# A change to a kernel

A Trainium2 kernel in Tile. Each change is traced through the code before it is run; then its result is given, and at the end why.

## The inputs

From the reference program:

~~~python
D_MODEL = 1024
BATCH = 1
SEQ = 512
DEPTH = 2
HEAD_DIM = 64
HEADS_A = 8
VDIM_A = 2 * HEAD_DIM
WIDTH_A = HEADS_A * VDIM_A
DILATED_GROUPS = ((128, 1), (512, 4), (2048, 16))
N_GROUPS_B = 3
HEADS_PER_GROUP_B = 4
HEADS_B = N_GROUPS_B * HEADS_PER_GROUP_B
WIDTH_B = HEADS_PER_GROUP_B * HEAD_DIM
D_FF = 4 * D_MODEL
ROPE_THETA = 500000.0
ROT_FRACTION = 4
Q_BLOCK = 128
EPS = 1e-6
NEG_INF = -1e30
Q_A_COLS = HEADS_A * 2 * HEAD_DIM
K_A_COLS = HEADS_A * 2 * HEAD_DIM
V_A_COLS = HEADS_A * VDIM_A
QKV_B_COLS = HEADS_B * HEAD_DIM
GATE_COLS = 2 * D_MODEL
IN_COLS = Q_A_COLS + K_A_COLS + V_A_COLS + 3 * QKV_B_COLS + GATE_COLS
IN_SPLITS = (
    Q_A_COLS,
    Q_A_COLS + K_A_COLS,
    Q_A_COLS + K_A_COLS + V_A_COLS,
    Q_A_COLS + K_A_COLS + V_A_COLS + QKV_B_COLS,
    Q_A_COLS + K_A_COLS + V_A_COLS + 2 * QKV_B_COLS,
    Q_A_COLS + K_A_COLS + V_A_COLS + 3 * QKV_B_COLS,
)
kernel_name = "hybrid_diffattn_dilated_encoder"
def setup_inputs(seed: int = 0) -> dict:
    key = jax.random.key(seed)
    ks = jax.random.split(key, 20)
    D = D_MODEL
    nrm = lambda k, shape, s: jax.random.normal(k, shape, jnp.float32) * s
    x = nrm(ks[0], (BATCH, SEQ, D), 1.0)
    c = nrm(ks[1], (BATCH, D), 1.0)
    offsets = jax.random.randint(ks[2], (BATCH, 1), 0, 1024, dtype=jnp.int32)
    positions = (jnp.arange(SEQ, dtype=jnp.int32)[None, :] + offsets).astype(jnp.int32)
    return {
        "x": x,
        "c": c,
        "positions": positions,
        "ada_w": nrm(ks[3], (DEPTH, D, 6 * D), D ** -0.5),
        "ada_b": nrm(ks[4], (DEPTH, 6 * D), 0.02),
        "norm_mix_g": 1.0 + nrm(ks[5], (DEPTH, D), 0.02),
        "norm_mlp_g": 1.0 + nrm(ks[6], (DEPTH, D), 0.02),
        "w_in": nrm(ks[7], (DEPTH, D, IN_COLS), D ** -0.5),
        "qk_gain_a": 1.0 + nrm(ks[8], (DEPTH, 2, HEAD_DIM), 0.02),
        "lambda_a": nrm(ks[9], (DEPTH, 4, HEAD_DIM), 0.1),
        "subln_g_a": 1.0 + nrm(ks[10], (DEPTH, VDIM_A), 0.02),
        "qk_gain_b": 1.0 + nrm(ks[11], (DEPTH, 2, HEAD_DIM), 0.02),
        "w_branch_a": nrm(ks[12], (DEPTH, WIDTH_A, D), WIDTH_A ** -0.5),
        "w_branch_b": nrm(ks[13], (DEPTH, WIDTH_B, D), WIDTH_B ** -0.5),
        "gate_bias": nrm(ks[14], (DEPTH, GATE_COLS), 0.02),
        "w_out": nrm(ks[15], (DEPTH, D, D), D ** -0.5),
        "w_mlp_up": nrm(ks[16], (DEPTH, D, D_FF), D ** -0.5),
        "w_mlp_down": nrm(ks[17], (DEPTH, D_FF, D), D_FF ** -0.5),
    }
def setup_inputs(seed=0):
    import zlib
    import numpy as np
    out = dict(_drawn_inputs(seed))
    spreads = {}
    factors = {'norm_mix_g': 8.0,
     'norm_mlp_g': 2.74,
     'qk_gain_a': 8.0,
     'lambda_a': 8.0,
     'subln_g_a': 8.0,
     'qk_gain_b': 8.0,
     'gate_bias': 8.0}
    for name, (base, spread) in spreads.items():
        noise = np.random.default_rng([zlib.crc32(name.encode()), seed]).standard_normal(out[name].shape)
        drawn = base * np.exp(spread * noise) if base else spread * noise
        out[name] = __import__('jax').numpy.asarray(drawn.astype(out[name].dtype))
    for name, factor in factors.items():
        out[name] = (out[name] * factor).astype(out[name].dtype)
    return out
~~~

## The kernel

This version passes the check below.

~~~python
import math
from contextlib import ExitStack
import numpy as np
import concourse.bass as bass
import concourse.tile as tile
from concourse import mybir
from concourse._compat import with_exitstack
F32 = mybir.dt.float32
R32 = mybir.dt.float32r
BF = mybir.dt.bfloat16
I32 = mybir.dt.int32
AF = mybir.ActivationFunctionType
OP = mybir.AluOpType
AX = mybir.AxisListType
DEPTH = 2
D = 1024
NT = 4
KT = 8
HEADS = 8
NFF = 32
FCH = 4
EPS = 1e-6
NEG = -1e30
ROT = 16
THETA = 500000.0
NB_Q = 14
def _pi_parts():
    two_pi = 2.0 * math.pi
    c1 = round(two_pi * 2.0 ** 8) / 2.0 ** 8
    c2 = round((two_pi - c1) * 2.0 ** 19) / 2.0 ** 19
    c3 = two_pi - c1 - c2
    return c1, c2, c3
@with_exitstack
def trunk(ctx, tc, x, c, pos, cols, rows, ada_w, w_qkv, w_gate, w_ba, w_bb, w_out, w_up, w_down, out):
    nc = tc.nc
    pool = lambda name, bufs=1, space=bass.MemoryType.SB: ctx.enter_context(
        tc.tile_pool(name=name, bufs=bufs, space=space))
    PS = bass.MemoryType.PSUM
    consts = pool("consts")
    smallp = pool("small", 24)
    msp = pool("ms", 4)
    bigp = pool("big", 24)
    rawp = pool("raw", 4)
    wp = pool("w", 5)
    halfp = pool("half", 10)
    pp = pool("p", 2)
    sp = pool("scr", 2)
    accp = pool("acc", 2, PS)
    ssp = pool("ss", 3, PS)
    tpp = pool("tp", 2, PS)
    pvp = pool("pv", 1, PS)
    dram = pool("dram", 1, bass.MemoryType.DRAM)
    def nosync(after, before):
        tc.add_manual_dep(after.ins, before.ins.name,
                          mybir.DependencyInfo(mybir.DependencyClass.NoSync,
                                               mybir.DependencyReason.DATA), reason="order")
    small = lambda shape, name: smallp.tile(shape, F32, name=name, tag="s")
    ordered = {"on": False}
    floor = [None]
    class Ordered:
        def __init__(self, eng):
            self.eng, self.last = eng, None
        def __getattr__(self, name):
            f = getattr(self.eng, name)
            def call(*a, **k):
                ins = f(*a, **k)
                if ordered["on"] and self.last is not None:
                    nosync(ins, self.last)
                self.last = ins
                return ins
            return call
    T_, V_, S_, G_ = Ordered(nc.tensor), Ordered(nc.vector), Ordered(nc.scalar), Ordered(nc.gpsimd)
    E_ = Ordered(nc.sync)
    matmul = T_.matmul
    transpose = T_.transpose
    big = lambda shape, dt, name: bigp.tile(shape, dt, name=name, tag="big")
    turns = [0]
    def acc(wide=True):
        turns[0] += 1
        if wide and turns[0] % 5 >= 2:
            return ssp.tile([128, 512], F32, name="acc", tag="s")
        return accp.tile([128, 512], F32, name="acc", tag="acc")
    tps = lambda: tpp.tile([128, 4, 128], F32, name="tp", tag="tp")
    cbc = consts.tile([128, D], F32, name="cbc")
    crow = rawp.tile([128, D], F32, name="crow", tag="raw")[0:1]
    E_.dma_start(crow, c)
    post = consts.tile([128, NT], I32, name="post")
    nc.scalar.dma_start(post, pos)
    colt = consts.tile([128, DEPTH, 81], F32, name="colt")
    nc.scalar.dma_start(colt, cols)
    gains = consts.tile([128, DEPTH, 2, 2, 64], F32, name="gains")
    adab = [colt[:, l, 0:48] for l in range(DEPTH)]
    gnorm = {(l, m): colt[:, l, 48 + 8 * m:56 + 8 * m] for l in range(DEPTH) for m in range(2)}
    gb = [colt[:, l, 64:80] for l in range(DEPTH)]
    modT = [consts.tile([128, 48], F32, name=f"modT{l}") for l in range(DEPTH)]
    sg = consts.tile([128, DEPTH], F32, name="sg")
    nlam = consts.tile([128, DEPTH], F32, name="nlam")
    ii = sp.tile([128, 128], F32, name="ii", tag="y")
    G_.iota(ii, pattern=[[-1, 128]], base=0, channel_multiplier=1, allow_small_or_imprecise_dtypes=True)
    identr = consts.tile([128, 128], R32, name="identr")
    V_.tensor_scalar(identr, ii, 0.0, None, op0=OP.is_equal)
    ident = identr.bitcast(F32)
    ones = sp.tile([1, 128], F32, name="ones", tag="y")
    V_.memset(ones, 1.0)
    half_neg = consts.tile([128, 8], F32, name="half_neg")
    V_.memset(half_neg, -0.5)
    sqs = [consts.tile([128, 4, 65], F32, name=f"sq{i}") for i in range(2)]
    for sq in sqs:
        V_.memset(sq[:, :, 64:65], EPS)
    sqn = [0]
    xr = {}
    def load_x(t, src):
        xt = big([128, D], F32, "xt")
        E_.dma_start(xt, src[t])
        return xt
    def ada(l, j, far=False, pool_=False):
        raw = big([128, D], F32, "raw") if far else rawp.tile([128, D], F32, name="raw", tag="raw")
        E_.dma_start(raw, ada_w[l, j])
        m, bias = modT[l][:, j:j + 1], adab[l][:, j:j + 1]
        def add():
            S_.activation(raw, raw, AF.Copy, accum_out=m)
            V_.tensor_add(m, m, bias)
        if pool_:
            G_.tensor_mul(raw, raw, cbc)
            return add
        else:
            ins = V_.tensor_tensor_reduce(raw, raw, cbc, 1.0, bias, OP.mult, OP.add, m)
            if floor[0] is not None:
                nosync(ins, floor[0])
    lam_init = [0.8 - 0.6 * math.exp(-0.3 * l) for l in range(DEPTH)]
    def lambdas():
        lamt = sp.tile([128, DEPTH, 2, 2, 64], F32, name="lamt", tag="f512", bufs=6)
        E_.dma_start(lamt, bass.AP(tensor=rows.tensor, offset=rows.offset + 512, ap=[[0, 128], [1, 512]]))
        for l in range(DEPTH):
            d2 = small([128, 2], "d2")
            lj = sp.tile([128, 2, 64], F32, name="lj", tag="y")
            V_.tensor_mul(lj, lamt[:, l, :, 0], lamt[:, l, :, 1])
            V_.reduce_sum(d2, lj, axis=AX.X)
            e2 = small([128, 2], "e2")
            S_.activation(e2, d2, AF.Exp)
            V_.tensor_sub(nlam[:, l:l + 1], e2[:, 1:2], e2[:, 0:1])
            V_.tensor_scalar(nlam[:, l:l + 1], nlam[:, l:l + 1], -lam_init[l], None, op0=OP.add)
            V_.tensor_scalar(sg[:, l:l + 1], colt[:, l, 80:81], 1.0 - lam_init[l], None, op0=OP.mult)
    magic = 1.5 * 2.0 ** 23
    sn = consts.tile([128, NT, 8], F32, name="sn")
    cs = consts.tile([128, NT, 8], F32, name="cs")
    nsn = consts.tile([128, NT, 8], F32, name="nsn")
    def angles():
        posf = small([128, NT], "posf")
        V_.tensor_copy(posf, post)
        inv_freq = (THETA ** (-np.arange(0, ROT, 2) / ROT)).astype(np.float32)
        kt4 = sp.tile([128, 4, NT, 8], F32, name="kt4", tag="y")
        kk, ka, kb, ang = (kt4[:, i] for i in range(4))
        for i in range(8):
            V_.tensor_scalar(ang[:, :, i], posf, float(inv_freq[i]), None, op0=OP.mult)
        V_.tensor_scalar(kk, ang, 1.0 / (2.0 * math.pi), magic, op0=OP.mult, op1=OP.add)
        V_.tensor_scalar(kk, kk, -magic, None, op0=OP.add)
        V_.tensor_scalar(ka, kk, 1.0 / 2048.0, magic, op0=OP.mult, op1=OP.add)
        V_.tensor_scalar(ka, ka, -magic, 2048.0, op0=OP.add, op1=OP.mult)
        V_.tensor_sub(kb, kk, ka)
        for cp in _pi_parts():
            for kx in (ka, kb):
                V_.scalar_tensor_tensor(ang, kx, -float(cp), ang, op0=OP.mult, op1=OP.add)
        lim = 3.1415925
        V_.tensor_scalar(ang, ang, lim, -lim, op0=OP.min, op1=OP.max)
        V_.scalar_tensor_tensor(kk, ang, -1.0, ang, op0=OP.mult, op1=OP.min)
        V_.tensor_scalar(kk, kk, math.pi / 2.0, None, op0=OP.add)
        def sines():
            S_.activation(sn, ang, AF.Sin)
            S_.activation(cs, kk, AF.Sin)
            V_.tensor_scalar(nsn, sn, -1.0, None, op0=OP.mult)
        return sines
    GT = consts.tile([128, NT, 4, 64], F32, name="GT")
    ST = consts.tile([128, NT, 2, 4, 16], F32, name="ST")
    def tables(l):
        g = gains[:, l]
        G_.tensor_scalar(g[:, :, 0], g[:, :, 0], 0.125, None, op0=OP.mult)
        g4 = g.rearrange("p a b d -> p (a b) d")
        G_.tensor_copy(GT, g4[:, None].to_broadcast([128, NT, 4, 64]))
        for hf in range(2):
            G_.tensor_mul(
                GT[:, :, :, 8 * hf:8 * hf + 8],
                g4[:, None, :, 8 * hf:8 * hf + 8].to_broadcast([128, NT, 4, 8]),
                cs[:, :, None].to_broadcast([128, NT, 4, 8]))
            for ab in range(2):
                for qk in range(2):
                    G_.tensor_mul(
                        ST[:, :, ab, 2 * qk:2 * qk + 2, 8 * hf:8 * hf + 8],
                        g[:, ab, qk, 8 - 8 * hf:16 - 8 * hf][:, None, None].to_broadcast([128, NT, 2, 8]),
                        (nsn, sn)[hf][:, :, None].to_broadcast([128, NT, 2, 8]))
    mask0 = consts.tile([128, 7, 128], BF, name="mask0")
    mask12 = consts.tile([128, 2, 128], BF, name="mask12")
    def masks():
        ii = sp.tile([128, 128], F32, name="ii", tag="y")
        G_.iota(ii, pattern=[[-1, 128]], base=0, channel_multiplier=1, allow_small_or_imprecise_dtypes=True)
        mf = pp.tile([128, 7, 128], F32, name="mf", tag="p")
        G_.iota(mf, pattern=[[-1, 7], [-4, 128]], base=3, channel_multiplier=4,
                allow_small_or_imprecise_dtypes=True)
        V_.scalar_tensor_tensor(mf, mf, -1.0, mf, op0=OP.mult, op1=OP.max)
        V_.tensor_scalar(mask0, mf, 64.0, NEG, op0=OP.is_gt, op1=OP.mult)
        V_.scalar_tensor_tensor(mf[:, 0], ii, -1.0, ii, op0=OP.mult, op1=OP.max)
        V_.tensor_scalar(mask12[:, 0], mf[:, 0], 64.0, NEG, op0=OP.is_gt, op1=OP.mult)
        V_.tensor_scalar(mf[:, 1], ii, 0.25, magic, op0=OP.mult, op1=OP.add)
        V_.tensor_scalar(mf[:, 1], mf[:, 1], -magic, -4.0, op0=OP.add, op1=OP.mult)
        V_.tensor_add(mf[:, 1], mf[:, 1], ii)
        V_.tensor_scalar(mf[:, 1], mf[:, 1], 0.0, -1.0, op0=OP.is_equal, op1=OP.add)
        V_.tensor_scalar(mask12[:, 1], mf[:, 1], -NEG, None, op0=OP.mult)
    def split_w(src, n=1024, scale=None, eng=None, spare=False):
        raw = rawp.tile([128, 1024], F32, name="raw", tag="raw")
        E_.dma_start(raw[:, :n], src)
        if spare:
            hi, lo = (big([128, 1024], R32, n_) for n_ in ("wh", "wl"))
        else:
            hi, lo = (wp.tile([128, 1024], R32, name=n_, tag=n_) for n_ in ("wh", "wl"))
        if scale is None:
            S_.activation(hi[:, :n], raw[:, :n], AF.Copy)
            (eng or V_).tensor_sub(lo[:, :n], raw[:, :n], hi[:, :n].bitcast(F32))
        else:
            S_.activation(hi[:, :n], raw[:, :n], AF.Copy, scale=scale)
            V_.scalar_tensor_tensor(lo[:, :n], raw[:, :n], scale, hi[:, :n].bitcast(F32),
                                           op0=OP.mult, op1=OP.subtract)
        return hi, lo
    def mm3(o, sh, sl, mh, ml, start, stop):
        matmul(o, sh, mh, start=start, stop=False)
        matmul(o, sh, ml, start=False, stop=False)
        matmul(o, sl, mh, start=False, stop=stop)
    def rsq(o, ms):
        G_.tensor_scalar(ms[:, 0:1], ms[:, 0:1], ms[:, 1:2], EPS, op0=OP.add, op1=OP.add)
        G_.tensor_tensor(o, ms[:, 0:1], half_neg[:, :1], op=OP.pow)
    def square(xt, ms, hf):
        junk = sp.tile([128, 512], BF, name="junk", tag="f512", bufs=6)
        S_.activation(junk, xt[:, 512 * hf:512 * hf + 512], AF.Square, scale=1.0 / 32.0, accum_out=ms[:, hf:hf + 1])
    def norm(l, m, t, xt, ms, aT, pairs):
        st = {}
        def scale():
            st["rs"] = small([128, 1], "rs")
            square(xt, ms, 1)
            rsq(st["rs"], ms)
        def scaled():
            st["n"] = big([128, D], F32, "n")
            V_.tensor_scalar(st["n"], xt, st["rs"], None, op0=OP.mult)
        def turn(qs=range(2)):
            n = st["n"]
            bT = modT[l][:, 24 * m:24 * m + 8]
            cols_ = slice(128 * t, 128 * t + 128)
            for q in qs:
                tp = tps()
                for k in range(4):
                    transpose(tp[:, k], n[:, (4 * q + k) * 128:(4 * q + k + 1) * 128], ident)
                h32 = sp.tile([128, 4, 128], F32, name="h32", tag="f512", bufs=6)
                for k in range(4):
                    kt = 4 * q + k
                    S_.activation(h32[:, k], tp[:, k], AF.Identity, scale=aT[:, kt:kt + 1], bias=bT[:, kt:kt + 1])
                for i in range(2):
                    HI.tensor_copy(pairs[2 * q + i][0][:, :, cols_], h32[:, 2 * i:2 * i + 2])
                for i in range(2):
                    hi, lo = pairs[2 * q + i]
                    V_.tensor_sub(lo[:, :, cols_], h32[:, 2 * i:2 * i + 2], hi[:, :, cols_].bitcast(F32))
        return scale, scaled, turn
    def order(on):
        ordered["on"] = on
        if on:
            for e in (T_, V_, S_, G_, E_):
                e.last = None
        else:
            floor[0] = V_.last
    def affine(l, m):
        aT = small([128, KT], "aT")
        sc = modT[l][:, 24 * m + 8:24 * m + 16]
        V_.scalar_tensor_tensor(aT, sc, 1.0, gnorm[l, m], op0=OP.add, op1=OP.mult)
        return aT
    def grow(l, m):
        g = pp.tile([128, D], F32, name="grow", tag="p")
        before = T_.last
        for q in range(2):
            tp = tps()
            for k in range(4):
                j = 24 * m + 16 + 4 * q + k
                ins = transpose(tp[:, k], modT[l][:, j:j + 1].to_broadcast([128, 128]), ident)
                if before is not None:
                    nosync(ins, before)
            S_.activation(g[:, 512 * q:512 * q + 512], tp.rearrange("p a b -> p (a b)"), AF.Copy)
        return g
    def qkv(l, p, ab, hT):
        w, kv, sts = [], [], []
        def outer(kt):
            if kt == 0:
                begin()
                for t in range(NT):
                    pool_, tag = ((ssp, "s"), (ssp, "s"), (ssp, "s"), (pvp, "pv"))[t]
                    sts[t]["ps"] = pool_.tile([128, 512], F32, name="acc", tag=tag)
            wh, wl = w[kt // 2]
            cw = slice(384 * (kt % 2), 384 * (kt % 2) + 384)
            for t in range(NT):
                tk = slice(128 * t, 128 * t + 128)
                mm3(sts[t]["ps"][:, :384], hT[kt][0][:, tk], hT[kt][1][:, tk], wh[:, cw], wl[:, cw],
                    kt == 0, kt == KT - 1)
        def load(i, spare=False):
            w.append(split_w(w_qkv[l, p, i], 768, spare=spare))
        def begin():
            kv.extend([big([128, 2, 512], R32, "q2"), big([128, 2, 512], R32, "k2"),
                       halfp.tile([128, 512], R32, name="kl", tag="half"),
                       halfp.tile([128, NT, 128], F32, name="v", tag="half")])
        def slot(t):
            st = {}
            sts.append(st)
            tk = slice(128 * t, 128 * t + 128)
            def part(k0, k1, f=None):
                if k0 == 0:
                    if t == 0:
                        begin()
                    st["ps"] = acc(False)
                for kt in range(k0, k1):
                    wh, wl = w[kt // 2]
                    cw = slice(384 * (kt % 2), 384 * (kt % 2) + 384)
                    mm3(st["ps"][:, :384], hT[kt][0][:, tk], hT[kt][1][:, tk], wh[:, cw], wl[:, cw],
                        kt == 0, kt == KT - 1)
                if k1 == KT and f is not None:
                    f(st["ps"][:, 384:512])
            def post1():
                ps, v = st["ps"], kv[3]
                ps4 = ps[:, :256].rearrange("p (a d) -> p a d", d=64)
                sq = sqs[sqn[0] % 2]
                sqn[0] += 1
                S_.activation(sq[:, :, :64], ps4, AF.Square, scale=0.125)
                S_.activation(v[:, t], ps[:, 256:384], AF.Copy)
                ms = small([128, 4], "ms4")
                rs = small([128, 4], "rs4")
                V_.reduce_sum(ms, sq, axis=AX.X)
                G_.tensor_tensor(rs, ms, half_neg[:, :4], op=OP.pow)
                y = st["y"] = sp.tile([128, 4, 64], F32, name="y", tag="y")
                g = GT[:, t, 2 * ab:2 * ab + 2][:, :, None].to_broadcast([128, 2, 2, 64])
                V_.tensor_mul(y.rearrange("p (a b) d -> p a b d", b=2),
                              ps4.rearrange("p (a b) d -> p a b d", b=2), g)
                sw = sp.tile([128, 4, 2, 8], F32, name="sw")
                V_.tensor_mul(sw, ps4[:, :, :16].rearrange("p a (h d) -> p a h d", h=2)[:, :, ::-1],
                              ST[:, t, ab].rearrange("p a (h d) -> p a h d", h=2))
                V_.tensor_add(y[:, :, :16], y[:, :, :16], sw.rearrange("p a h d -> p a (h d)"))
                G_.tensor_mul(y, y, rs[:, :, None].to_broadcast([128, 4, 64]))
            def post2():
                y = st["y"]
                T = sp.tile([128, 12, 64], R32, name="T", tag="T", bufs=3)
                S_.activation(T[:, 0:10:3], y, AF.Copy)
                V_.tensor_copy(T[:, 5:9:3], y[:, 2:4])
                V_.tensor_sub(T[:, 1:3], y[:, 0:2], T[:, 0:4:3].bitcast(F32))
                V_.tensor_sub(T[:, 10:12], y[:, 2:4], T[:, 6:10:3].bitcast(F32))
                st["T"] = T.rearrange("p a d -> p (a d)")
            def turn():
                q2, k2, kl, _ = kv
                T = st["T"]
                tp = tps()
                for i, a in enumerate((0, 128, 320, 512)):
                    transpose(tp[:, i].bitcast(R32), T[:, a:a + 128], identr)
                S_.activation(q2[:, :, tk], tp[:, 0:2], AF.Copy)
                S_.activation(k2[:, :, tk], tp[:, 2:4], AF.Copy)
            def turn_kl(o):
                transpose(o.bitcast(R32), st["T"][:, 640:768], identr)
                V_.tensor_copy(kv[2][:, tk], o)
            return {"bank": lambda: st["ps"],
                    "parts": [lambda f: part(0, 3), lambda f: part(3, 6), lambda f: part(6, 8, f)],
                    "turn": turn, "kl": turn_kl, "post1": post1, "post2": post2}
        return {"kv": kv, "load": load, "outer": outer, "slots": [slot(t) for t in range(NT)]}
    last_exp = [None]
    def scores(o, c, qt, kv, ks):
        q2, k2, kl, _ = kv
        matmul(o, q2[:, c, qt], k2[:, c, ks], start=True, stop=False)
        r = slice(64 * c, 64 * c + 64)
        matmul(o, q2[r, c, qt], kl[r, ks], start=False, stop=True)
    def to_T(src, dst):
        tp = tps()
        for t in range(NT):
            transpose(tp[:, t], src[:, t], ident)
        tpf = tp.rearrange("p a b -> p (a b)")
        S_.activation(dst[:, 0], tpf, AF.Copy)
        V_.tensor_sub(dst[:, 1], tpf, dst[:, 0].bitcast(F32))
    def att_a(l, kv, oaT):
        st = {}
        def begin():
            st["pv"] = pvp.tile([128, NT, 128], F32, name="pv", tag="pv")
            st["r"] = small([128, NT, 2], "r0")
        def tile_(t):
            u = {}
            qt = slice(128 * t, 128 * t + 128)
            def score():
                if t == 0:
                    begin()
                nm = small([128, 2], "nm")
                p = u["p"] = pp.tile([128, 2, 512], F32, name="p", tag="p")
                sm = u["sm"] = small([128, 2], "sm")
                ss = [ssp.tile([128, 512], F32, name="s", tag="s") for _ in range(2)]
                for cc in range(2):
                    scores(ss[cc], cc, qt, kv, slice(0, 512))
                    V_.reduce_max(nm[:, cc:cc + 1], ss[cc], axis=AX.X, negate=True)
                    last_exp[0] = S_.activation(p[:, cc], ss[cc], AF.Exp, bias=nm[:, cc:cc + 1],
                                                accum_out=sm[:, cc:cc + 1])
            def mix():
                p, sm, r2 = u["p"], u["sm"], st["r"][:, t]
                V_.reciprocal(r2, sm)
                rho = small([128, 1], "rho")
                V_.scalar_tensor_tensor(rho, sm[:, 0:1], nlam[:, l:l + 1], r2[:, 1:2], op0=OP.mult, op1=OP.mult)
                V_.scalar_tensor_tensor(p[:, 0], p[:, 1], rho, p[:, 0], op0=OP.mult, op1=OP.add)
            def turn():
                tp = tps()
                for k in range(4):
                    transpose(tp[:, k], u["p"][:, 0, 128 * k:128 * k + 128], ident)
                u["wT"] = sp.tile([128, 4, 128], F32, name="wT", tag="f512", bufs=6)
                S_.activation(u["wT"], tp, AF.Copy)
            def value():
                for k in range(4):
                    matmul(st["pv"][:, t], u["wT"][:, k], kv[3][:, k], start=k == 0, stop=k == 3)
            def leave():
                pv = st["pv"]
                if t == 0:
                    st["so"] = small([128, NT], "so")
                    st["o"] = sp.tile([128, NT, 128], F32, name="o", tag="f512", bufs=6)
                o = st["o"]
                S_.activation(o[:, t], pv[:, t], AF.Square, scale=st["r"][:, t, 0:1],
                              accum_out=st["so"][:, t:t + 1])
                S_.activation(o[:, t], pv[:, t], AF.Copy)
                if t == NT - 1:
                    after()
            return {"score": (0, score), "mix": (0, mix), "turn": (2, turn), "value": (2, value),
                    "leave": (3, leave)} | ({"out": (4, lambda: to_T(st["o"], oaT))} if t == NT - 1 else {})
        def after():
            r0, so, o = st["r"][:, :, 0], st["so"], st["o"]
            G_.tensor_scalar(so, so, 1.0 / 128.0, EPS, op0=OP.mult, op1=OP.add)
            f = small([128, NT], "f")
            G_.tensor_tensor(f, so, half_neg[:, :NT], op=OP.pow)
            G_.tensor_mul(f, f, r0)
            G_.tensor_mul(o, o, f[:, :, None].to_broadcast([128, NT, 128]))
        return [tile_(t) for t in range(NT)]
    def att_b(kvs, obT):
        st = {}
        def begin():
            st["pv"] = pvp.tile([128, NT, 2, 64], F32, name="pvb", tag="pv")
            st["sum"] = small([128, NT, 2], "sall")
        def tile_(t, hd):
            u = {}
            qt = slice(128 * t, 128 * t + 128)
            hc = slice(64 * hd, 64 * hd + 64)
            def score():
                if t == 0 and hd == 0:
                    begin()
                s0 = ssp.tile([128, 512], F32, name="s0", tag="s")
                s1 = ssp.tile([128, 512], F32, name="s1", tag="s")
                scores(s0, hd, qt, kvs[0], slice(0, 512))
                for g in (1, 2):
                    scores(s1[:, 128 * g - 128:128 * g], hd, qt, kvs[g], qt)
                e = u["e"] = pp.tile([128, 6, 128], F32, name="e", tag="p")
                n1 = small([128, 1], "n1")
                n2 = small([128, 1], "n2")
                V_.tensor_tensor_reduce(
                    e[:, 0:4].rearrange("p a b -> p (a b)"), s0,
                    mask0[:, 3 - t:7 - t].rearrange("p a b -> p (a b)"),
                    -1.0, 1e38, OP.add, OP.min, n1)
                V_.tensor_tensor_reduce(
                    e[:, 4:6].rearrange("p a b -> p (a b)"), s1[:, 0:256],
                    mask12.rearrange("p a b -> p (a b)"), -1.0, n1, OP.add, OP.min, n2)
                last_exp[0] = S_.activation(e, e, AF.Exp, bias=n2, scale=-1.0,
                                                   accum_out=st["sum"][:, t, hd:hd + 1])
            def turn():
                u["wT"] = []
                for a, n in ((0, 4), (4, 2)):
                    tp = tps()
                    for k in range(n):
                        transpose(tp[:, k], u["e"][:, a + k], ident)
                    wt = sp.tile([128, 4, 128], F32, name="wT", tag="f512", bufs=6)
                    S_.activation(wt[:, :n], tp[:, :n], AF.Copy)
                    u["wT"].append(wt)
            def value():
                pv = st["pv"]
                for k in range(4):
                    matmul(pv[:, t, hd], u["wT"][0][:, k], kvs[0][3][:, k, hc], start=k == 0, stop=False)
                for g in (1, 2):
                    matmul(pv[:, t, hd], u["wT"][1][:, g - 1], kvs[g][3][:, t, hc],
                           start=False, stop=g == 2)
            return {"score": (0, score), "turn": (1, turn), "value": (1, value)} | (
                {"leave": (2, after), "out": (3, lambda: to_T(st["o"], obT))}
                if t == NT - 1 and hd == 1 else {})
        def after():
            rb = small([128, NT, 2], "rb")
            V_.reciprocal(rb, st["sum"])
            o = st["o"] = sp.tile([128, NT, 128], F32, name="ob", tag="f512", bufs=6)
            V_.tensor_mul(o.rearrange("p t (a d) -> p t a d", a=2), st["pv"],
                                 rb[:, :, :, None].to_broadcast([128, NT, 2, 64]))
        return [tile_(t, hd) for t in range(NT) for hd in range(2)]
    def proj_T(w, kts, srcT, o=None):
        ps = acc() if o is None else o
        for i, kt in enumerate(kts):
            wh, wl, c0 = w[i]
            cw = slice(c0, c0 + 128)
            mm3(ps, wh[:, cw], wl[:, cw], srcT[kt][:, 0], srcT[kt][:, 1], i == 0, i == len(kts) - 1)
        return ps
    HI = V_
    NRAW = 3
    SPILL = 2
    POOLED = (2,5)
    spilled = dram.tile([KT, 2, 128, 512], F32, name="spilled")
    EARLY = 3
    LAG = 2
    STRIDE = 2
    TURN = 28
    FIRST = 0
    AHEAD = 4
    def halves(hT):
        pairs = [[big([128, 2, 512], R32, "hT") for _ in range(2)] for _ in range(KT // 2)]
        hT.extend((pairs[kt // 2][0][:, kt % 2], pairs[kt // 2][1][:, kt % 2]) for kt in range(KT))
        return pairs
    def prepare(l):
        hT = []
        return hT, [qkv(l, p, int(p < 6), hT) for p in range(NB_Q)]
    def first_norm():
        nT = [big([128, 2, 512], F32, "nT") for _ in range(4)]
        rs, ns = {}, {}
        def scale(t):
            ms = small([128, 2], "ms")
            rs[t] = small([128, 1], "rs")
            if t < 2:
                for hf in range(2):
                    square(xr[t], ms, hf)
                rsq(rs[t], ms)
            else:
                junk = pp.tile([128, D], F32, name="junk", tag="p")
                V_.tensor_tensor_reduce(junk, xr[t], xr[t], 1.0 / D, EPS, OP.mult, OP.add, ms[:, 0:1])
                G_.tensor_tensor(rs[t], ms[:, 0:1], half_neg[:, :1], op=OP.pow)
        def scaled(t):
            ns[t] = pp.tile([128, D], F32, name="n", tag="p")
            V_.tensor_scalar(ns[t], xr[t], rs[t], None, op0=OP.mult)
        def turn(t):
            for q in range(2):
                tp = tps()
                for k in range(4):
                    transpose(tp[:, k], ns[t][:, (4 * q + k) * 128:(4 * q + k + 1) * 128], ident)
                for i in range(2):
                    S_.activation(nT[2 * q + i][:, :, 128 * t:128 * t + 128], tp[:, 2 * i:2 * i + 2], AF.Copy)
        return nT, scale, scaled, turn
    def first_products(nT, turn, hT, pieces, gslots):
        aT = small([128, KT], "aT")
        gdone = [0] * len(gslots)
        def scales(kt):
            ada(0, 8 + kt, True)
        def rest(kt):
            add = ada(0, kt, True, kt in POOLED)
            if kt % 2 == 0:
                pieces[0]["load"](kt // 2)
            if add is not None:
                add()
        scales(0)
        rest(0)
        turn(3)
        for kt in range(KT):
            V_.scalar_tensor_tensor(aT[:, kt:kt + 1], modT[0][:, 8 + kt:9 + kt], 1.0,
                                    gnorm[0, 0][:, kt:kt + 1], op0=OP.add, op1=OP.mult)
            h32 = sp.tile([128, 512], F32, name="h32", tag="f512", bufs=6)
            S_.activation(h32, nT[kt // 2][:, kt % 2], AF.Identity, scale=aT[:, kt:kt + 1],
                          bias=modT[0][:, kt:kt + 1])
            S_.activation(hT[kt][0], h32, AF.Copy)
            if kt + 1 < KT:
                scales(kt + 1)
            V_.tensor_sub(hT[kt][1], h32, hT[kt][0].bitcast(F32))
            if kt < len(gslots):
                gslots[kt]["load"](True)
            if kt + 1 < KT:
                rest(kt + 1)
            if kt > 5:
                pieces[1]["load"](2 * kt - 12)
                pieces[1]["load"](2 * kt - 11)
            pieces[0]["outer"](kt)
            for i in range(min(kt + 1, len(gslots))):
                gslots[i]["outer"](gdone[i], kt + 1)
                gdone[i] = kt + 1
        lambdas()
        masks()
        for g in gslots:
            g["spill"]()
    order(True)
    for t in range(NT):
        xr[t] = load_x(t, x)
    E_.dma_start(gains, bass.AP(tensor=rows.tensor, offset=rows.offset, ap=[[0, 128], [1, 512]]))
    sines = angles()
    nT, first_scale, first_scaled, first_turn = first_norm()
    def silu(q):
        tp = tps().rearrange("p a b -> p (a b)")
        matmul(tp, ones, crow[:, 512 * q:512 * q + 512], start=True, stop=True)
        S_.activation(cbc[:, 512 * q:512 * q + 512], tp, AF.Silu)
    silu(0)
    first_scale(0)
    silu(1)
    first_scale(1)
    first_scaled(0)
    first_turn(0)
    first_scaled(1)
    first_turn(1)
    first_scale(2)
    first_scale(3)
    sines()
    first_scaled(2)
    first_turn(2)
    first_scaled(3)
    tables(0)
    for l in range(DEPTH):
        if l == 0:
            hT, pieces = prepare(0)
            halves(hT)
        else:
            hT, pieces = nxt
        if l == 0:
            xsrc = x
        else:
            xsrc = x2d
        gates = {}
        def gate_slot(j, i):
            st = {}
            def load(spare=False):
                st["w"] = split_w(w_gate[l, 8 * i + j], spare=spare)
            def outer(k0, k1):
                if k0 == 0:
                    pool_, tag = ((tpp, "tp"), (accp, "acc"))[i]
                    st["ps"] = pool_.tile([128, 512], F32, name="acc", tag=tag)
                wh, wl = st["w"]
                for kt in range(k0, k1):
                    cw = slice(128 * kt, 128 * kt + 128)
                    mm3(st["ps"], wh[:, cw], wl[:, cw], hT[kt][0], hT[kt][1], kt == 0, kt == KT - 1)
            def spill():
                raw = sp.tile([128, 512], F32, name="graw", tag="f512", bufs=6)
                S_.activation(raw, st["ps"], AF.Copy)
                E_.dma_start(spilled[j, i], raw)
            def fetch():
                if i == 0:
                    gates[j] = [halfp.tile([128, 512], F32, name="gate", tag="half") for _ in range(2)]
                E_.dma_start(gates[j][i], spilled[j, i])
                st["src"] = gates[j][i]
                sigmoid()
            def part(k0, k1):
                if k0 == 0:
                    if i == 0:
                        gates[j] = [halfp.tile([128, 512], F32, name="gate", tag="half") for _ in range(2)]
                    if "w" not in st:
                        load()
                    st["ps"] = acc(j >= NRAW)
                wh, wl = st["w"]
                for kt in range(k0, k1):
                    cw = slice(128 * kt, 128 * kt + 128)
                    mm3(st["ps"], wh[:, cw], wl[:, cw], hT[kt][0], hT[kt][1], kt == 0, kt == KT - 1)
                if k1 == KT:
                    src = st["ps"]
                    if j < NRAW:
                        S_.activation(gates[j][i], src, AF.Copy)
                        src = gates[j][i]
                    st["src"] = src
                    if j >= NRAW:
                        sigmoid()
            def sigmoid():
                ins = S_.activation(gates[j][i], st["src"], AF.Sigmoid,
                                           bias=gb[l][:, 8 * i + j:8 * i + j + 1])
                nosync(ins, last_exp[0])
            return {"parts": [lambda f: part(0, 3), lambda f: part(3, 6), lambda f: part(6, 8)],
                    "sigmoid": sigmoid, "load": load, "outer": outer, "spill": spill, "fetch": fetch}
        done = 0
        if l == 0:
            done = NT
            spill_slots = {(j, i): gate_slot(j, i) for j in range(KT - SPILL, KT) for i in range(2)}
            first_products(nT, first_turn, hT, pieces, list(spill_slots.values()))
        oaT = [big([128, 2, 512], R32, "oaT") for _ in range(HEADS)]
        obT = [big([128, 2, 512], R32, "obT") for _ in range(2)]
        slots = []
        for p in range(NB_Q):
            slots += pieces[p]["slots"]
        gslots = [gate_slot(j, i) for j in range(NRAW) for i in range(2)]
        slots += gslots
        due = {}
        tiles = []
        for hf in range(2):
            kvs = [pieces[3 * hf + g]["kv"] for g in range(3)]
            for k, tl in enumerate(att_b(kvs, obT[hf])):
                tiles.append((12 + LAG + 12 * hf + k // 2, k % 2, tl))
        for h in range(HEADS):
            for k, tl in enumerate(att_a(l, pieces[6 + h]["kv"], oaT[h])):
                tiles.append((28 + LAG + 4 * h + k, 0, tl))
        for at, side, tl in tiles:
            for name, (d, stage) in tl.items():
                due.setdefault((at + d, side, name), []).append(stage)
        nq = 4 * NB_Q
        loads = {}
        for p in range(1 + (l == 0), NB_Q):
            for i, (ds, at) in enumerate(((-3, 0), (-1, 1), (-1, 2), (-1, 3))):
                loads.setdefault((4 * p + ds, at), []).append(lambda p=p, i=i: pieces[p]["load"](i))
        for k in range(nq, len(slots)):
            loads.setdefault((k - 1, 1), []).append(slots[k]["load"])
        mods = {k: 16 + i for i, k in enumerate(range(56, 62, 1))}
        MODS = len(mods)
        post1_at, post2_at, turn_at = {}, {}, {}
        for k in range(nq):
            at = k + 1 if k >= done else STRIDE * k + done + FIRST
            post1_at.setdefault((at, k < done), []).append(slots[k])
            post2_at.setdefault((at + (k < done), k < done), []).append(slots[k])
            if k < TURN:
                turn_at.setdefault((at + 2 + (k < done), False), []).append(slots[k])
            else:
                turn_at.setdefault((at + 1, True), []).append(slots[k])
        for k in range(done, max(len(slots), max(x[0] for x in due) + 1)):
            def run(*names):
                for side, n in names:
                    for f in due.get((k, side, n), []):
                        f()
            def load(at):
                for f in loads.get((k, at), []):
                    f()
            if l > 0 and k in early:
                early[k]()
            parts = slots[k]["parts"] if k < len(slots) else [lambda f: None] * 3
            for sl in turn_at.get((k, False), []):
                sl["turn"]()
                sl["kl"]((sl if sl in slots[:done] else slots[k - 1])["bank"]()[:, 384:512])
            for sl in post2_at.get((k, True), []):
                sl["post2"]()
            for sl in post1_at.get((k, False), []):
                sl["post1"]()
            run((0, "leave"), (1, "leave"))
            load(0)
            parts[0](None)
            run((0, "turn"), (0, "score"))
            load(1)
            run((0, "mix"))
            for sl in post2_at.get((k, False), []):
                sl["post2"]()
            parts[1](None)
            run((1, "turn"), (1, "score"))
            due_t = turn_at.get((k, True), [])
            for sl in due_t:
                sl["turn"]()
            load(2)
            parts[2](due_t[0]["kl"] if due_t and k < nq else None)
            if k >= nq:
                for sl in due_t:
                    sl["kl"](tps()[:, 0])
            for sl in post1_at.get((k, True), []):
                sl["post1"]()
            load(3)
            if l == 0 and k in mods:
                ada(0, mods[k])
            run((0, "value"), (1, "value"), (0, "out"), (1, "out"))
        order(False)
        for g in gslots:
            g["sigmoid"]()
        x1 = {}
        zT = []
        wb = None
        for j in range(KT):
            for jj in range(NRAW if j == 0 else j + AHEAD, min(j + 1 + AHEAD, KT)):
                for i in range(2):
                    if l == 0 and (jj, i) in spill_slots:
                        spill_slots[jj, i]["fetch"]()
                        continue
                    for f in gate_slot(jj, i)["parts"]:
                        f(None)
            if l == 0:
                for i in range(MODS + 16 + j, 40, KT):
                    ada(0, i)
            gt = gates[j]
            wh, wl = split_w(w_ba[l, j], scale=sg[:, l:l + 1])
            psa = proj_T([(wh, wl, 128 * k) for k in range(KT)], range(KT), oaT)
            if j % 4 == 0:
                wb = split_w(w_bb[l, j // 4])
            psb = proj_T([(wb[0], wb[1], 256 * (j % 4) + 128 * k) for k in range(2)], range(2), obT)
            za = sp.tile([128, 512], F32, name="za", tag="f512", bufs=6)
            zb = sp.tile([128, 512], F32, name="zb", tag="f512", bufs=6)
            V_.tensor_mul(za, psa, gt[0])
            V_.tensor_mul(zb, psb, gt[1])
            G_.tensor_add(za, za, zb)
            z = big([128, 2, 512], R32, "zT")
            S_.activation(z[:, 0], za, AF.Copy)
            V_.tensor_sub(z[:, 1], za, z[:, 0].bitcast(F32))
            zT.append(z)
        if l + 1 < DEPTH:
            tables(l + 1)
        gm = grow(l, 0)
        hF = []
        pF = halves(hF)
        up = {}
        ms = {}
        for cc in range(2):
            w = [split_w(w_out[l, cc, i], spare=cc == 1 and i == 0) for i in range(4)]
            if cc == 1:
                norms = []
                aT = affine(l, 1)
                order(True)
            cs_ = slice(512 * cc, 512 * cc + 512)
            for t in range(NT):
                if cc == 0:
                    x1[t] = load_x(t, xsrc)
                ps = acc()
                tk = slice(128 * t, 128 * t + 128)
                for kt in range(KT):
                    wh, wl = w[kt // 2]
                    cw = slice(512 * (kt % 2), 512 * (kt % 2) + 512)
                    mm3(ps, zT[kt][:, 0, tk], zT[kt][:, 1, tk], wh[:, cw], wl[:, cw], kt == 0, kt == KT - 1)
                d = sp.tile([128, 512], F32, name="d", tag="f512", bufs=6)
                V_.tensor_mul(d, ps, gm[:, cs_])
                V_.tensor_add(x1[t][:, cs_], x1[t][:, cs_], d)
                if cc == 0:
                    ms[t] = msp.tile([128, 2], F32, name="ms2", tag="ms")
                    square(x1[t], ms[t], 0)
                else:
                    norms.append(norm(l, 1, t, x1[t], ms[t], aT, pF))
                    if t > 0:
                        norms[t - 1][2]([0])
                    norms[t][0]()
                    if t > 0:
                        norms[t - 1][2]([1])
                    norms[t][1]()
                    if t > 0:
                        up[t - 1] = [split_w(w_up[l, t - 1])]
        def up_part(j, lo, hi):
            if j not in up:
                up[j] = [split_w(w_up[l, j])]
            if lo == 0:
                up[j].append(acc())
            (wh, wl), ps = up[j]
            hs = slice(lo, hi)
            for kt in range(KT):
                kc = slice(128 * kt, 128 * kt + 128)
                mm3(ps[:, hs], wh[:, kc], wl[:, kc], hF[kt][0][:, hs], hF[kt][1][:, hs], kt == 0, kt == KT - 1)
            return ps
        for j in range(EARLY):
            up_part(j, 0, 256)
            if j == 1:
                norms[3][2]()
        order(False)
        if l + 1 < DEPTH:
            x2d = dram.tile([NT, 128, D], F32, name=f"x2d{l}")
        for fc in range(NFF // FCH):
            uT = []
            last = fc == NFF // FCH - 1
            for f in range(FCH):
                j = fc * FCH + f
                ps = up_part(j, 256, 512) if j < EARLY else up_part(j, 0, 512)
                r = sp.tile([128, 512], F32, name="r", tag="f512", bufs=6)
                q = sp.tile([128, 512], F32, name="q", tag="f512", bufs=6)
                u = big([128, 2, 512], R32, "uT")
                S_.activation(r, ps, AF.Relu)
                V_.scalar_tensor_tensor(q, ps, 0.0, r, op0=OP.max, op1=OP.mult)
                S_.activation(u[:, 0], q, AF.Copy)
                V_.tensor_sub(u[:, 1], q, u[:, 0].bitcast(F32))
                uT.append(u)
                if l == 0 and fc == 0:
                    for i in range(2):
                        ada(0, 40 + 2 * f + i)
            if fc == 0:
                gf = grow(l, 1)
            if last and l + 1 < DEPTH:
                nxt = prepare(l + 1)
                for i in range(2):
                    nxt[1][0]["load"](i, True)
            for cc in range(2):
                w = [split_w(w_down[l, fc, cc, i]) for i in range(2)]
                cs_ = slice(512 * cc, 512 * cc + 512)
                if last and l + 1 < DEPTH and cc == 0:
                    nxt[1][0]["load"](2)
                ahead = last and cc == 1 and l + 1 < DEPTH
                if ahead:
                    pairs = halves(nxt[0])
                    aT = affine(l + 1, 0)
                    norms = []
                    order(True)
                for t in range(NT):
                    ps = acc()
                    tk = slice(128 * t, 128 * t + 128)
                    for f in range(FCH):
                        wh, wl = w[f // 2]
                        cw = slice(512 * (f % 2), 512 * (f % 2) + 512)
                        mm3(ps, uT[f][:, 0, tk], uT[f][:, 1, tk], wh[:, cw], wl[:, cw], f == 0, f == FCH - 1)
                    d = sp.tile([128, 512], F32, name="d", tag="f512", bufs=6)
                    V_.tensor_mul(d, ps, gf[:, cs_])
                    (V_ if last else G_).tensor_add(x1[t][:, cs_], x1[t][:, cs_], d)
                    if last and l == DEPTH - 1:
                        E_.dma_start(out[t, :, cs_], x1[t][:, cs_])
                    if last and l + 1 < DEPTH and cc == 0:
                        ms[t] = msp.tile([128, 2], F32, name="ms2", tag="ms")
                        square(x1[t], ms[t], 0)
                    if ahead:
                        norms.append(norm(l + 1, 0, t, x1[t], ms[t], aT, pairs))
                        if t > 1:
                            norms[t - 2][2]([0])
                        norms[t][0]()
                        E_.dma_start(x2d[t], x1[t])
                        if t > 0:
                            norms[t - 1][1]()
                        if t > 1:
                            norms[t - 2][2]([1])
                if ahead:
                    nxt[1][0]["load"](3)
                    norms[3][1]()
                    early = {i: norms[2 + i][2] for i in range(2)}
            if l + 1 < DEPTH and not last:
                for i in range(8 if fc < 6 else 0):
                    ada(l + 1, fc * 8 + i)
_ORDER = ["x", "c", "pos", "cols", "rows", "ada_w", "w_qkv", "w_gate", "w_ba", "w_bb", "w_out", "w_up",
          "w_down"]
def _layout(i):
    C = np.ascontiguousarray
    a = {}
    a["x"] = C(np.asarray(i["x"])[0].reshape(128, NT, D).transpose(1, 0, 2))
    a["c"] = C(i["c"])
    a["pos"] = C(np.asarray(i["positions"])[0].reshape(128, NT))
    a["ada_w"] = C(np.asarray(i["ada_w"]).transpose(0, 2, 1)).reshape(DEPTH, 48, 128, D)
    per_col = lambda n, k: np.asarray(i[n]).reshape(DEPTH, k, 128).transpose(2, 0, 1)
    a["cols"] = C(np.concatenate([per_col("ada_b", 48), per_col("norm_mix_g", 8), per_col("norm_mlp_g", 8),
                                  per_col("gate_bias", 16), per_col("subln_g_a", 1)], axis=2))
    a["rows"] = C(np.concatenate([
        np.stack([np.asarray(i["qk_gain_a"]), np.asarray(i["qk_gain_b"])], axis=1).ravel(),
        np.asarray(i["lambda_a"]).ravel()]))
    w = np.asarray(i["w_in"]).reshape(DEPTH, 4, 2, 128, -1)
    starts = [[o + 256 * g + 128 * hf for o in (3072, 3840, 4608)] for hf in range(2) for g in range(3)]
    starts += [[o + 128 * h for o in (0, 1024, 2048)] for h in range(HEADS)]
    pieces = []
    for st in starts:
        pc = np.concatenate([w[..., s:s + 128] for s in st], axis=-1)
        pieces.append(pc.transpose(0, 1, 3, 2, 4).reshape(DEPTH, 4, 128, 768))
    a["w_qkv"] = C(np.stack(pieces, axis=1))
    def stationary(m):
        dd, k, n = m.shape
        return C(m.reshape(dd, k // 128, 128, n // 128, 128).transpose(0, 3, 2, 1, 4)).reshape(
            dd, n // 128, 128, k)
    def moving(m):
        dd, k, n = m.shape
        return C(m.reshape(dd, k // 256, 2, 128, n // 512, 512).transpose(0, 4, 1, 3, 2, 5)).reshape(
            dd, n // 512, k // 256, 128, 1024)
    a["w_gate"] = stationary(np.asarray(i["w_in"])[:, :, 5376:])
    a["w_ba"] = stationary(np.asarray(i["w_branch_a"]))
    a["w_bb"] = C(stationary(np.asarray(i["w_branch_b"])).reshape(DEPTH, 2, 4, 128, 256)
                  .transpose(0, 1, 3, 2, 4)).reshape(DEPTH, 2, 128, 1024)
    a["w_out"] = moving(np.asarray(i["w_out"]))
    a["w_up"] = stationary(np.asarray(i["w_mlp_up"]))
    wd = moving(np.asarray(i["w_mlp_down"]))
    nf = NFF // FCH
    a["w_down"] = C(wd.reshape(DEPTH, 2, nf, FCH // 2, 128, 1024).transpose(0, 2, 1, 3, 4, 5))
    return a
def kernel(**inputs):
    import concourse.bacc as bacc
    from concourse.bass_utils import run_bass_kernel_spmd
    a = _layout(inputs)
    nc = bacc.Bacc("TRN2", target_bir_lowering=False, num_devices=1, dynamic_dma_scratch_size=1024)
    arrays, args = {}, []
    for name in _ORDER:
        arrays[f"in_{name}"] = a[name]
        args.append(nc.dram_tensor(f"in_{name}", a[name].shape, mybir.dt.from_np(a[name].dtype),
                                   kind="ExternalInput").ap())
    args.append(nc.dram_tensor("out_x", (NT, 128, D), F32, kind="ExternalOutput").ap())
    with tile.TileContext(nc, schedule_with_timeline_sim=True) as tc:
        trunk(tc, *args)
    r = run_bass_kernel_spmd(nc, [arrays], core_ids=[0])
    y = np.asarray(r.results[0]["out_x"])
    return np.ascontiguousarray(y.transpose(1, 0, 2)).reshape(1, 512, D)
~~~

## The check

Each version is built for the chip and then run in the instruction-level simulator with its race detector on. The run must end, and the outputs must be finite and agree with the reference within bounds. A version can fail by a data race, a semaphore race, a deadlock, NaN or inf, wrong values, a read of memory that it has not written, or a refusal by the build. The simulator fills memory that was never written with NaN and refuses most reads of bytes that still belong to an earlier tile. Tile gives a tile its slot at its first write; tiles of one tag take their slots in the order in which the code first writes them, while other ready work may be reordered; a deadlock over slots is found when the kernel is built.

## Change 1, to the kernel above

~~~diff
--- before.py
+++ after.py
@@ -309,7 +309,7 @@
                 if k0 == 0:
                     if t == 0:
                         begin()
-                    st["ps"] = acc(False)
+                    st["ps"] = acc(4 * p + t in WIDE)
                 for kt in range(k0, k1):
                     wh, wl = w[kt // 2]
                     cw = slice(384 * (kt % 2), 384 * (kt % 2) + 384)
@@ -499,6 +499,7 @@
     EARLY = 3
     LAG = 2
     STRIDE = 2
+    WIDE = (*range(13),*range(19,24))
     TURN = 28
     FIRST = 0
     AHEAD = 4
@@ -863,6 +864,7 @@
                     aT = affine(l + 1, 0)
                     norms = []
                     order(True)
+                    nxt[1][0]["load"](3)
                 for t in range(NT):
                     ps = acc()
                     tk = slice(128 * t, 128 * t + 128)
@@ -889,9 +891,8 @@
                         if t > 1:
                             norms[t - 2][2]([1])
                 if ahead:
-                    nxt[1][0]["load"](3)
                     norms[3][1]()
-                    early = {i: norms[2 + i][2] for i in range(2)}
+                    early = {1 + i: norms[2 + i][2] for i in range(2)}
             if l + 1 < DEPTH and not last:
                 for i in range(8 if fc < 6 else 0):
                     ada(l + 1, fc * 8 + i)
~~~

### Trace

1. The diff, in order.
- `part` now calls `acc(4 * p + t in WIDE)` instead of `acc(False)`. A qkv slot's PSUM bank may therefore come from `ssp` (tag "s", 3 banks) rather than only `accp` (tag "acc", 2 banks).
- `WIDE` covers slot numbers 0 to 12 and 19 to 23, in both layers.
- `nxt[1][0]["load"](3)` moves from after the last token loop to before it (tags "raw", "wh", "wl").
- `early` has keys 1 and 2 instead of 0 and 1, which shifts when `hT` columns of tokens 2 and 3 are written in layer 1.

2. Is `WIDE` bound before use? It is assigned in `trunk` beside `STRIDE`, and `part` first runs inside the layer loop below it. It is bound.

3. Which bank does each layer 0 slot take? `turns` moves only in `acc`. Before the slot loop of layer 0, `first_products` uses `outer`, which takes tiles directly: `((ssp, "s"), (ssp, "s"), (ssp, "s"), (pvp, "pv"))[t]` for pieces[0], and `((tpp, "tp"), (accp, "acc"))[i]` for the gates. None of these calls `acc`, so `turns[0]` is 0 when the loop opens at `done = NT` = 4. At k=4, p=1 and t=0: 4 is in `WIDE`, turns becomes 1, 1 % 5 = 1, so `accp`. At k=5: 5 is in `WIDE`, turns becomes 2, and `turns[0] % 5 >= 2` holds, so the tile comes from `ssp`.

4. Is an `ssp` bank free at k=5? `pool("ss", 3, PS)` has three, and slots 0, 1 and 2 were written into all three by `outer`. Their later accessors follow from `at = k + 1 if k >= done else STRIDE * k + done + FIRST`, which gives 4, 6 and 8.
- `post1_at` places `post1` at the end of iterations 4, 6 and 8.
- `turn_at.setdefault((at + 2 + (k < done), False), [])` places the turns at 7, 9 and 11.
- There, `sl["kl"]((sl if sl in slots[:done] else slots[k - 1])["bank"]()[:, 384:512])` transposes into the slot's own bank, and a Vector copy reads it.

So the three banks are last touched at k=7, 9 and 11. At k=5 none is released, even though slot 0's `post1` has gone by.

5. Could the k=7 transpose run before slot 5's matmuls and free the bank? `order(True)` was called before the layer loop, and `order(False)` comes only after the slot loop. In `Ordered.call`, `nosync(ins, self.last)` chains every TensorE instruction to the previous one. Both `matmul` and `transpose` come from `T_`. The order on TensorE is therefore slot 5's first `mm3` at k=5, then k=6, then slot 0's `turn_kl` transpose at k=7. The first write of slot 5's tile needs a released bank, the release needs `turn_kl`, and `turn_kl` stands behind that first write. That closes a cycle.

6. Could a fourth bank exist, or the tile be placed elsewhere? The pools hold 2 + 3 + 2 + 1 = 8 banks, which is the whole of PSUM by the Trainium skill's PSUM page, and tag "s" is limited to its 3. The passing form called `acc(False)` there, which always took `accp`. The layer 0 scores, the next users of tag "s", begin at 12 + LAG = 14, after k=11. The old code thus never asked for tag "s" during this window.

7. Does the shifted `early` starve a reader? Slot 2 reads token columns 256 to 383 at k=2, and `norms[2]` writes them at k=1. Slot 3 reads columns 384 to 511 at k=3, written at k=2 by `norms[3]`. The call `early[k]()` precedes `parts` in its iteration. Values are ready in time.

8. Does the moved load disturb tag "wh"? Loads 0 and 1 are spare tiles from `big`. Loads 2 and 3 and the two pairs of `w_down` at cc=1 make four pairs among five, with earlier pairs released by finished matmuls. Nothing blocks there.

9. Slots 19 to 23 hold one "s" bank while a score takes two, which makes three. The second score reuses the two released by the Vector reductions. This fits if reached.

10. The cycle in steps 4 and 5 arises in layer 0 at slot 5 on every schedule, since both the slot count and the TensorE order are fixed. It precedes every other place touched. The forecast is a slot deadlock, found while the kernel is built.

Verdict before the run: it deadlocks (chance of passing: 4 in 100).

### Result

The version deadlocked.

~~~text
DeadlockException: Deadlock detected!
Tile acc_773 (needed by I-774, InstMatmult from kernel.py::66) is waiting for a slot of tag 's' of pool 'ss' (bufs=3); all of that tag's slots are held by acc_319, acc_320, acc_321.
Tile raw_1186 (needed by I-1187, InstDMACopy from kernel.py::66) is waiting for a slot of tag 'raw' (without tag= or offset=, a tile's tag is its name) of pool 'raw' (bufs=4); all of that tag's slots are held by raw_1042, raw_902, raw_922, raw_934.
If the tiles on a line above must be live at the same time, raise bufs= for their tag or give some of them another tag.
  line 951, in kernel: with tile.TileContext(nc, schedule_with_timeline_sim=True) as tc:
~~~

## Trying a fix

Step 5 found it: acc_773 is slot 5's bank of tag 's' in pool 'ss', and holders acc_319, acc_320 and acc_321 match slots 0, 1 and 2. The repair must keep layer 0 off that tag until iteration 7 releases the first holder; raw_1186 likely waits behind it.

~~~diff
--- before.py
+++ after.py
@@ -310,5 +310,5 @@
                     if t == 0:
                         begin()
-                    st["ps"] = acc(4 * p + t in WIDE)
+                    st["ps"] = acc(4 * p + t in WIDE and (l > 0 or 4 * p + t > 6))
                 for kt in range(k0, k1):
                     wh, wl = w[kt // 2]
~~~

Slots 5 and 6 return to accp. Slot 7 follows slot 0's kl copy; slots 10, 11 and 12 follow releases of slots 1, 2 and 7 or of one another. Slots 20 to 22 lie between scores at 17 and 26, and each bank is left one iteration later. The counter turns is unchanged. The risk is slot 7, which leans on a release in its own iteration, but its kl transpose and copy precede parts[0]. Layer 1 starts with free banks. Chance of passing: 88 in 100.

The patched version passed the check.

The run confirms that the cycle is gone and nothing else in the change fails the check; the patched version was not run on a chip. It cures the fault and gives up the wide bank only for layer 0's slots 5 and 6. "Layer 1 starts with free banks" is too strong: the last `w_down` products may still hold some, but their Vector multiplies are written earlier.

## Why change 1 failed

The rule comes from the code and the message: a tag has `bufs` slots, and once all are held a tile gets one only after an earlier holder's last access. Where, for every holder, that access or one that it depends on stands behind the new tile's first write on an engine whose order is forced, neither can go first. Here slot 0's last access is a Vector copy, and the transpose that it reads from stands behind slot 5's first matmul. Before the change `acc(False)` kept these slots in `accp`, whose two banks are each left one iteration after they are filled.

On a chip. The build stops while the instructions are being ordered, so no program exists and nothing reaches a chip.

On a chip. The build stops while the instructions are being ordered, so no program exists and nothing reaches a chip.

The trace in hindsight. The forecast was right. Steps 3 to 5 decided it.

Step 9 is false: "hold one "s" bank while a score takes two". No score falls at k=19 to 23; `att_b` scores stand at k=14 to 17 and 26 to 29, and `att_a` starts at 30.

The patched version keeps the moved load and the shifted `early`, so steps 7 and 8 met no objection from the check, though neither hunk was run alone.

To carry over. When a kernel lets a tile draw from another pool's tag, list who holds that tag's slots at its first write, in each layer, and check that at least one holder's last access, and all that it depends on, can run before that write where an engine's order is forced.
